# Transformer block: gated linear attention, indexed sparse attention, routed expert MLP

A Trainium2 kernel in Tile, and a series of changes to it. Each change is traced through the code, then its result is given.

The kernel normalises eight tiles of 128 rows into `hnh` and `hnl`, a high and a low part, and `mm3` builds a projection from three matmuls per block of the contraction. The linear attention keeps one state per chunk of 64 rows in four rotating `sns` slots, which `keys_values` writes and `queries` reads. A second attention chooses columns by index scores, takes a softmax with its extreme subtracted, transposes the weights in `ptrans` and sums in `values`; gated branches, `w_out` and an expert stage follow. Many SBUF buffers are fixed kilobyte ranges of one tile `G`, cut out by `V`, and PSUM tiles come from the tags A, B and C with 2, 3 and 1 slots. The framework tracks each overlapping access in program order and places the semaphores, so what a read finds in a reused range follows from where the code writes the call.

## The inputs

The reference program's inputs, by name, type and shape:

~~~text
x: float32 [1, 1024, 1024]
g_mix: float32 [1, 1024]
w_in: float32 [1, 1024, 5432]
w_alpha2: float32 [1, 16, 256]
b_alpha: float32 [1, 256]
g_gla: float32 [1, 128]
w_br_gla: float32 [1, 512, 1024]
g_q: float32 [1, 64]
g_k: float32 [1, 64]
rel_bias: float32 [32, 8]
w_br_att: float32 [1, 512, 1024]
w_out: float32 [1, 1024, 1024]
g_ffn: float32 [1, 1024]
w_rg: float32 [1, 1024, 4]
b_rg: float32 [1, 4]
w_re: float32 [1, 1024, 32]
b_re: float32 [1, 32]
w_gate: float32 [1, 32, 1024, 128]
w_up: float32 [1, 32, 1024, 128]
w_down: float32 [1, 32, 128, 1024]
~~~

## The kernel

This version passes the check below. Parts that the changes do not touch are left out, as marked.

~~~python
import math
from contextlib import ExitStack
import numpy as np
import concourse.bass as bass
import concourse.tile as tile
from concourse import mybir
from concourse.bass import ds
from concourse._compat import with_exitstack
F32 = mybir.dt.float32
F32R = mybir.dt.float32r
BF16 = mybir.dt.bfloat16
I32 = mybir.dt.int32
AF = mybir.ActivationFunctionType
ALU = mybir.AluOpType
AX = mybir.AxisListType
PSUM = bass.MemoryType.PSUM
DRAM = bass.MemoryType.DRAM
SCHED = mybir.DependencyInfo(mybir.DependencyClass.NoSync, mybir.DependencyReason.SCHED_ONLY)
SYNC = mybir.DependencyInfo(mybir.DependencyClass.Sync, mybir.DependencyReason.SCHED_ONLY)
P = 128
G_KB, Q1_KB, TOP_KB = 92, 64, 51.5
T = 1024
D = 1024
NT = T // P
KT = D // P
H = 8
EPS = 1e-6
NEG = -1e30
SENT = -3.0e38
R = 96
OOB = 1 << 20
NE = 32
NB = 10
SLOTS = (NB + 1) * R
C_QA, C_KA, C_VA, C_RA, C_ALR = 0, 256, 512, 1024, 1536
C_QB, C_KB, C_VB, C_QI, C_GA, C_GB = 1552, 2064, 2576, 3088, 3384, 4408
def _bucket(rel):
    n = np.abs(rel)
    nf = np.maximum(n, 1).astype(np.float32)
    large = 8 + (np.log(nf / np.float32(8)) / np.float32(math.log(16.0)) * np.float32(8)).astype(np.int32)
    large = np.minimum(large, 15)
    return np.where(rel > 0, 16, 0) + np.where(n < 8, n, large)
_COLS = [("ident", P), ("suf", P), ("lt", P), ("ones", P), ("cmask", P), ("ind2", 2), ("iota_e", NE),
         ("tok", NT), ("tie8", 8), ("tie4", 4), ("thr", NB), ("pid", 1)]
_OFF = {}
# ... lines 46 to 49 left out
C_W = _o
def _constants():
    c = np.zeros((P, C_W), np.float32)
    p = np.arange(P)
    def put(name, v):
        o, w = _OFF[name]
        c[:, o:o + w] = v
# ... lines 57 to 72 left out
    oh[:, 512 + NE * NB:] = np.tile(np.arange(NB) + 1, NE)[None, :]
# ... lines 74 to 79 left out
def block_kernel(ctx, tc, x, g_mix, w_in, w_alpha2, b_alpha, g_gla, w_br_gla, g_q, g_k, rel_bias, w_br_att,
# ... lines 81 to 86 left out
    sb = ctx.enter_context(tc.tile_pool(name="sb", bufs=1))
    psA = ctx.enter_context(tc.tile_pool(name="psA", bufs=2, space=PSUM))
    psB = ctx.enter_context(tc.tile_pool(name="psB", bufs=3, space=PSUM))
    psC = ctx.enter_context(tc.tile_pool(name="psC", bufs=1, space=PSUM))
    drp = ctx.enter_context(tc.tile_pool(name="drp", bufs=1, space=DRAM))
    G = sb.tile([P, G_KB * 256], F32, name="G")
    q1s = ctx.enter_context(ExitStack())
    Q1 = q1s.enter_context(tc.tile_pool(name="q1", bufs=1, reuse_waits="tile")).tile([P, Q1_KB * 256], F32R, name="Q1")
    def V(kb, n, dt=F32):
        o = int(kb * 256)
        assert o + n <= G_KB * 256
        a = G[:, o:o + n]
        return a if dt is F32 else a.bitcast(dt)
    def Q(kb, n):
        return Q1[:, int(kb * 256):int(kb * 256) + n]
    phase = ctx.enter_context(ExitStack())
    def new_phase(name):
        phase.close()
        return phase.enter_context(tc.tile_pool(name=name, bufs=1, reuse_waits="tile"))
    def dump(name, ap):
        if name in dbg:
            nc.sync.dma_start(dbg[name], ap)
    def bankA(name):
        return psA.tile([P, 2, 512], F32, tag="A", name=name)
    def bankB(name):
        return psB.tile([P, 512], F32, tag="B", name=name)
    def bankC(name):
        return psC.tile([P, 512], F32, tag="C", name=name)
    def f(ap):
        return ap.bitcast(F32)
    cc = V(0, C_W)
    gmix = V(81, 1024)
    xts = [V(o, 1024) for o in (39, 43, 12, 16, 20, 24)]
    def load_x(i, eng):
        eng.dma_start(xts[i % 6], x[i * P:(i + 1) * P, :])
    load_x(0, nc.sync)
    nc.sync.dma_start(gmix, g_mix.to_broadcast([P, D]))
    nc.sync.dma_start(cc, cst)
    def C(name):
        o, w = _OFF[name]
        return cc[:, o:o + w]
    ident = C("ident")
    co = [C_W]
    def small(n, dt=F32):
        o = co[0]
        co[0] += n
        assert co[0] <= 12 * 256, co[0]
        a = G[:, o:o + n]
        return a if dt is F32 else a.bitcast(dt)
    sm_i = {}
    def ring(name, n, bufs):
        if name not in sm_i:
            sm_i[name] = [[small(n) for _ in range(bufs)], 0]
        r = sm_i[name]
        r[1] += 1
        return r[0][(r[1] - 1) % bufs]
    epsc, onec, bigc = small(1), small(1), small(1)
    nc.gpsimd.memset(epsc, EPS)
    nc.gpsimd.memset(onec, 1.0)
    nc.gpsimd.memset(bigc, 3e38)
    MAGIC = 0x5F3759DF
    def rsqrt(dst, ss, n, w):
        v, t, r = (ring(f"{k}_{w}", w, 2) for k in ("nv", "nt", "nr"))
        nc.vector.tensor_scalar(v, ss, 1.0 / n, EPS, op0=ALU.mult, op1=ALU.add)
        nc.vector.tensor_scalar(r.bitcast(I32), v.bitcast(I32), 1, None, op0=ALU.logical_shift_right)
        nc.vector.tensor_scalar(r.bitcast(I32), r.bitcast(I32), -1.0, float(MAGIC), op0=ALU.mult, op1=ALU.add)
        for k in range(3):
            nc.vector.tensor_mul(t, r, r)
            nc.vector.scalar_tensor_tensor(t, t, -0.5, v, op0=ALU.mult, op1=ALU.mult)
            nc.vector.scalar_tensor_tensor(dst if k == 2 else r, t, 1.5, r, op0=ALU.add, op1=ALU.mult)
    nc.scalar.preload_act_table_set("natural_log_exp_and_others")
    def rstd_of(dst, ss, n):
        nc.scalar.activation(dst, ss, AF.Ln, scale=1.0 / n, bias=epsc)
        nc.scalar.activation(dst, dst, AF.Exp, scale=-0.5)
    Q2t = new_phase("top1").tile([P, 32 * 256], F32R, name="Q2")
    side = ctx.enter_context(ExitStack())
    def new_side(name):
        side.close()
        return side.enter_context(tc.tile_pool(name=name, bufs=1, side="right", reuse_waits="tile"))
    def Q2(kb, n):
        return Q2t[:, int(kb * 256):int(kb * 256) + n]
    hnh = Q(0, 8192).rearrange("p (k t) -> p k t", k=KT)
    hnl = Q(32, 8192).rearrange("p (k t) -> p k t", k=KT)
    def wchunk(raw, hi, lo, kt, n, parts, eng=None):
        r3, hi, lo = (t.rearrange("p (k c) -> p k c", k=kt) for t in (raw, hi, lo))
        c0 = 0
        for src, w in parts:
            nc.sync.dma_start(r3[:, :, c0:c0 + w], src.rearrange("(k p) c -> p k c", p=P))
            c0 += w
        nc.scalar.activation(hi, r3, AF.Copy)
        (eng or nc.vector).tensor_sub(lo, r3, f(hi))
        return hi, lo
    def mm3(o, kt, lh, ll, rh, rl):
        seq = []
        for k in range(kt):
            seq += [(lh(k), rh(k)), (lh(k), rl(k)), (ll(k), rh(k))]
        for i, (a, b) in enumerate(seq):
            nc.tensor.matmul(o, a, b, start=(i == 0), stop=(i == len(seq) - 1))
    def tcproj(o, i, wh, wl, c0, n):
        s = slice(i * P, (i + 1) * P)
        mm3(o, KT, lambda k: hnh[:, k, s], lambda k: hnl[:, k, s],
            lambda k: wh[:, k, c0:c0 + n], lambda k: wl[:, k, c0:c0 + n])
    wslot = [0]
    def next_w(kt, n, parts):
        b = 16 * (wslot[0] % 2)
        wslot[0] += 1
        eng = nc.gpsimd if wslot[0] > 8 else None
        return wchunk(V(29, kt * n), Q2(b, kt * n), Q2(b + 8, kt * n), kt, n, parts, eng)
    IW = 312
    s1 = new_side("side1")
    KL = 5
    rawi, wih = (t.rearrange("p (k c) -> p k c", k=KT) for t in (V(29, KT * IW), Q2(0, KT * IW)))
    wils = [t.rearrange("p (k c) -> p k c", c=IW) for t in (Q2(9.75, KL * IW), s1.tile([P, (KT - KL) * IW], F32R, name="wil")[:, :])]
    for k0 in (0, 4):
        ks = slice(k0, k0 + 4)
        for c0, w, o in ((C_QI, 296, 0), (C_ALR, 16, 296)):
            nc.sync.dma_start(rawi[:, ks, o:o + w], w_in[:, c0:c0 + w].rearrange("(k p) c -> p k c", p=P)[:, ks])
        if k0 == 0:
            load_x(1, nc.sync)
    for i in range(2, 6):
        load_x(i, nc.sync)
    def split_wi(k0, k1):
        nc.scalar.activation(wih[:, k0:k1], rawi[:, k0:k1], AF.Copy)
        for m, (b0, b1) in enumerate(((k0, min(k1, KL)), (max(k0, KL), k1))):
            if b0 < b1:
                nc.vector.tensor_sub(wils[m][:, b0 - KL * m:b1 - KL * m], rawi[:, b0:b1], f(wih[:, b0:b1]))
    wslot[0] = 1
    wa = small(256)
# ... lines 215 to 220 left out
    nc.sync.dma_start(ggl, g_gla.rearrange("a d -> d a"))
    nc.vector.tensor_scalar(gq8, gq8, 0.125, None, op0=ALU.mult)
    nc.vector.tensor_scalar(ggl, ggl, 0.5, None, op0=ALU.mult)
    wisc = small(NT * 8).rearrange("p (i h) -> p i h", i=NT)
    qir = V(59, 1536).rearrange("p (i c) -> p i c", i=NT - 2)
    kist = s1.tile([P, 1024], F32R, name="kist")[:, :]
    qst = [s1.tile([P, 1024], F32R, name=f"qs{j}") for j in range(2)]
    alrT = V(55, 1024)
    Et = V(65, 2048).rearrange("p (i c) -> p i c", i=NT)
    qT = V(73, 2048).rearrange("p (a t) -> p a t", a=2)
    dec = small(32).rearrange("p (a c) -> p a c", a=2)
    def norm_x(i):
        ts_ = slice(i * P, (i + 1) * P)
        xt = xts[i % 6]
        xs = V(47 + 4 * (i % 2), 1024)
        ss = ring("ss", 1, 2)
        nc.scalar.activation(xs, xt, AF.Square, accum_out=ss)
        rs = ring("rs", 1, 2)
        rstd_of(rs, ss, D)
        nc.vector.scalar_tensor_tensor(xs, xt, rs, gmix, op0=ALU.mult, op1=ALU.mult)
        if i < 2:
            load_x(i + 6, nc.gpsimd)
        pt = bankA(f"xT{i}")
        ptf = pt.rearrange("p a (b t) -> p (a b) t", b=4)
        for k in range(KT):
            nc.tensor.transpose(ptf[:, k, :], xs[:, k * P:(k + 1) * P], ident)
        if i == 0:
            split_wi(0, 4)
        nc.scalar.activation(hnh[:, :, ts_], ptf, AF.Copy)
        nc.vector.tensor_sub(hnl[:, :, ts_], ptf, f(hnh[:, :, ts_]))
    norm_x(0)
    split_wi(4, 8)
    norm_x(1)
    for i in range(NT):
        ts_ = slice(i * P, (i + 1) * P)
        if i + 2 < NT:
            norm_x(i + 2)
        pp = bankB(f"pidx{i}")
        mm3(pp[:, :IW], KT, lambda k: hnh[:, k, ts_], lambda k: hnl[:, k, ts_],
            lambda k: wih[:, k, :], lambda k: wils[k // KL][:, k % KL, :])
        if i >= 2:
            nc.scalar.activation(qir[:, i - 2, :], pp[:, :256], AF.Copy)
            nc.vector.tensor_scalar(wisc[:, i, :], pp[:, 288:296], 8 ** -0.5 * 32 ** -0.5, None, op0=ALU.mult)
        ka = ring("ka", 145, 2)
        nc.vector.tensor_copy(ka[:, 0:P].rearrange("p (j d) -> p j d", j=4),
                              pp[:, 256:288][:, None, :].to_broadcast([P, 4, 32]))
        nc.vector.tensor_copy(ka[:, P:P + 16], pp[:, 296:312])
        nc.gpsimd.memset(ka[:, P + 16:P + 17], 1.0)
        p2 = bankC(f"pka{i}")
        nc.tensor.transpose(p2[:, 0:P], ka[:, 0:P], ident)
        nc.tensor.transpose(p2[0:17, P:2 * P], ka[:, P:P + 17], ident)
        nc.vector.tensor_copy(kist[:, ts_], p2[:, 0:P])
        for j in (1, 3):
            q = slice(32 * j, 32 * j + 32)
            nc.vector.tensor_sub(kist[q, ts_], p2[q, 0:P], f(kist[q, ts_]))
        nc.vector.tensor_copy(alrT[:17, ts_], p2[0:17, P:2 * P])
# ... lines 277 to 288 left out
        nc.scalar.activation(Et[:, i, :], pr[:, :256], AF.Exp, scale=1.0 / 16)
        nc.scalar.activation(dec[:, :, 2 * i:2 * i + 2], pr[:, 256:260].rearrange("p (a c) -> p a c", a=2), AF.Exp,
                             scale=1.0 / 16)
    sc = {}
# ... lines 293 to 297 left out
    for i in range(2, NT):
        W = (i + 1) * P
        qd = V(39 + 4 * (i % 2), 1024)
        nc.gpsimd.tensor_copy(qd.rearrange("p (h j d) -> p h j d", h=H, j=4),
                              qir[:, i - 2, :].rearrange("p (h d) -> p h d", h=H)[:, :, None, :].to_broadcast([P, H, 4, 32]))
        pq = bankA(f"pq{i}").rearrange("p a (b t) -> p (a b) t", b=4)
        for h in range(H):
# ... lines 305 to 307 left out
        nc.vector.tensor_sub(qs[64:], pq[64:], f(qs[64:]))
        npc = 1 if W <= 512 else 2
        wp = W // npc
        scv = sc[i].rearrange("p (a w) -> p a w", a=npc)
        for h in range(H):
# ... lines 313 to 318 left out
            if h == 0:
                nc.vector.tensor_scalar(scv, rl, wisc[:, i, 0:1], None, op0=ALU.mult)
            else:
                nc.vector.scalar_tensor_tensor(scv, rl, wisc[:, i, h:h + 1], scv, op0=ALU.mult, op1=ALU.add)
        nc.gpsimd.memset(sc[i][:64, W - 64:], NEG)
        dump(f"sc{i}", sc[i])
    if stop == "idx":
# ... lines 326 to 332 left out
    for a in range(2):
        for th in range(2):
            pp = bankB(f"pqa{a}{th}")
            cs, t2 = slice(a * P, (a + 1) * P), slice(th * 512, th * 512 + 512)
            mm3(pp, KT, lambda k: wh[:, k, cs], lambda k: wl[:, k, cs], lambda k: hnh[:, k, t2], lambda k: hnl[:, k, t2])
            nc.scalar.activation(qT[:, a, t2], pp, AF.Copy, scale=0.125)
    vo = V(39, 4096).rearrange("p (i c) -> p i c", i=NT)
    sns = [V(55 + j, 256) for j in range(4)]
    nc.gpsimd.memset(sns[3], 0.0)
    us, osss = {}, {}
    def keys_values(i):
        pu = bankA(f"pu{i}")[:, :, :256].rearrange("p s (a d) -> p s a d", a=2)
        for s in range(2):
            r64 = slice(64 * s, 64 * s + 64)
            for h in range(4):
                a, hh = divmod(h, 2)
                nc.tensor.matmul(pu[64 * hh:64 * hh + 64, s, a, :], Et[r64, i, h * 64:(h + 1) * 64],
                                 vo[r64, i, h * P:(h + 1) * P], start=True, stop=True)
        us[i] = V((63, 90)[i % 2], 512).rearrange("p (s a d) -> p s a d", s=2, a=2)
        nc.scalar.activation(us[i], pu, AF.Copy)
        for s in range(2):
            c = 2 * i + s
            new, old = (sns[m % 4].rearrange("p (a d) -> p a d", a=2) for m in (c, c + 3))
            nc.gpsimd.tensor_mul(new, old, dec[:, :, c:c + 1].to_broadcast([P, 2, P]))
            nc.gpsimd.tensor_add(new, new, us[i][:, s])
    def queries(i):
        po = bankA(f"po{i}")
        pov = po[:, :, :256].rearrange("p b (a d) -> p a b d", a=2)
        for s in range(2):
            c = 2 * i + s
            for h in range(4):
                a, hh = divmod(h, 2)
                d64 = slice(64 * hh, 64 * hh + 64)
                nc.tensor.matmul(po[64 * s:64 * s + 64, hh, a * P:(a + 1) * P], qT[d64, a, c * 64:(c + 1) * 64],
                                 sns[c % 4][d64, a * P:(a + 1) * P], start=True, stop=True)
        if i % 4 == 0:
            osss[0] = ring("oss", 16, 2).rearrange("p (i h) -> p i h", i=4)
        oss = osss[0]
        for h in range(4):
            a, hh = divmod(h, 2)
            jk = V(81 + 0.5 * (4 * (i % 2) + h), P)
            nc.scalar.activation(jk, po[:, hh, a * P:(a + 1) * P], AF.Square, accum_out=oss[:, i % 4, h:h + 1])
        nc.scalar.activation(vo[:, i, :].rearrange("p (a b d) -> p a b d", a=2, b=2), pov, AF.Copy)
        if i % 4 == 3:
            rs = ring("rs16", 16, 2)
            rsqrt(rs, oss.rearrange("p i h -> p (i h)"), 128, 16)
            for j in range(4):
                v4 = vo[:, i - 3 + j, :].rearrange("p (h d) -> p h d", h=4)
                nc.vector.tensor_mul(v4, v4, rs[:, 4 * j:4 * j + 4, None].to_broadcast([P, 4, P]))
    for a in range(2):
        wh, wl = next_w(KT, 256, [(w_in[:, C_VA + 256 * a:C_VA + 256 * a + 256], 256)])
        for i in range(NT):
            pp = bankB(f"pv{a}{i}")
            tcproj(pp[:, :256], i, wh, wl, 0, 256)
            nc.scalar.activation(vo[:, i, a * 256:(a + 1) * 256], pp[:, :256], AF.Copy)
            if a == 1:
                if i >= 1 + 1:
                    queries(i - 1 - 1)
                if i >= 1:
                    keys_values(i - 1)
    for i in range(NT, NT + 1 + 1):
        if i == NT:
            keys_values(i - 1)
        queries(i - 1 - 1)
    oTd = drp.tile([512, T], F32, name="oTd")
    def to_T(i):
        pt = bankC(f"poT{i}").rearrange("p (h t) -> p h t", h=4)
        for h in range(4):
            nc.tensor.transpose(pt[:, h, :], vo[:, i, h * P:(h + 1) * P], ident)
        ot = V(59 + 2 * (i % 2), 512).rearrange("p (h t) -> p h t", h=4)
        nc.scalar.activation(ot, pt, AF.Copy, scale=ggl)
        nc.sync.dma_start(oTd.rearrange("(h d) t -> d h t", h=4)[:, :, i * P:(i + 1) * P], ot)
    nr = 0
    for a in range(2):
        wh, wl = next_w(KT, 256, [(w_in[:, C_RA + 256 * a:C_RA + 256 * a + 256], 256)])
        for i in range(NT):
            pp = bankB(f"pra{a}{i}")
            tcproj(pp[:, :256], i, wh, wl, 0, 256)
            th = V(85 + nr % 2, 256)
            t2 = V(87 + nr % 2, 256)
            nr += 1
            nc.scalar.activation(th, pp[:, :256], AF.Tanh, scale=0.5)
            nc.scalar.activation(t2, pp[:, :256], AF.Copy)
            nc.vector.scalar_tensor_tensor(t2, th, 1.0, t2, op0=ALU.add, op1=ALU.mult)
            vv = vo[:, i, a * 256:(a + 1) * 256]
            nc.gpsimd.tensor_mul(vv, vv, t2)
            if a == 1 and i >= 3:
                to_T(i - 3)
    for i in range(NT - 3, NT):
        to_T(i)
    dump("oT", oTd.rearrange("(h d) t -> d h t", h=4))
    if stop == "gla":
        return
    rb = small(8)
    nc.sync.dma_start(rb[:32], rel_bias)
    ohs = V(89, 384)
    nc.sync.dma_start(ohs[:32], onehot[:32, :384])
    pl = bankC("plut")
    nc.tensor.matmul(pl[:8, :384], rb[:32, :8], ohs[:32, :384], start=True, stop=True)
    lut = V(90.5, 384)
    nc.vector.tensor_copy(lut[:8], pl[:8, :384])
    lutd = drp.tile([8, 384], F32, name="lutd")
    nc.sync.dma_start(lutd, lut[:8])
    s2 = new_side("side2")
    Tb = s2.tile([P, 2048], F32, name="Tb").rearrange("p (h s) -> p h s", h=H)
    rb2 = s2.tile([P, 1024], F32, name="rbc")[:, :]
    rbct = [rb2[:, :512], rb2[:, 512:]]
    sm7 = s2.tile([P, 7 * 256], F32, name="sm7")[:, :]
    sm0 = bands = [sm7[:, 256 * j:256 * j + 256] for j in range(7)]
    gd = [drp.tile([D, T], F32, name=f"gd{g}") for g in range(2)]
    ng = 0
    for g, c0 in ((0, C_GA), (1, C_GB)):
        for c4 in range(4):
            if (g, c4) == (0, 2):
# ... lines 447 to 453 left out
                for j in range(4):
                    pf = bankB(f"pflip{j}")
                    nc.tensor.matmul(pf, flip, bandt[j // 2][:, 512 * (j % 2):512 * (j % 2) + 512], start=True, stop=True)
                    nc.scalar.activation(Tb[:, 2 * j:2 * j + 2, :], pf.rearrange("p (h s) -> p h s", h=2), AF.Copy)
                nc.vector.tensor_tensor(Tb[:, :, P:], Tb[:, :, P:], C("cmask")[:, None, :].to_broadcast([P, H, P]), op=ALU.add)
                dump("Tb", Tb)
            wh, wl = next_w(KT, 256, [(w_in[:, c0 + 256 * c4:c0 + 256 * c4 + 256], 256)])
            for a in range(2):
                pg = bankA(f"pg{g}{c4}{a}")
                cs = slice(a * P, (a + 1) * P)
                for th in range(2):
                    t2 = slice(th * 512, th * 512 + 512)
                    mm3(pg[:, th, :], KT, lambda k: wh[:, k, cs], lambda k: wl[:, k, cs],
                        lambda k: hnh[:, k, t2], lambda k: hnl[:, k, t2])
# ... lines 468 to 477 left out
    atf = kf.rearrange("p i (a t) -> p i a t", a=4)
    lohi = (slice(0, 64), slice(64, P))
    def prep(i):
        ts_ = slice(i * P, (i + 1) * P)
        for src, g8, isk in ((kf, gk8, True), (qf, gq8, False)):
            pk = bankB(f"p{'k' if isk else 'q'}T{i}").rearrange("p (a t) -> p a t", a=4)
            for a in range(4):
                nc.tensor.transpose(pk[:, a, :], src[:, i, a * P:(a + 1) * P], ident)
            for j, r in enumerate(lohi):
                if isk:
                    hi, hi2, lo = kst[:64, j::2, ts_], None, kst[64:, j::2, ts_]
                else:
                    hi, hi2, lo = qhh[i][:64, j::2, :], qhh[i][64:, j::2, :], qlo[i][:64, j::2, :]
                nc.scalar.activation(hi, pk[r], AF.Copy, scale=g8[r])
                if hi2 is not None:
                    nc.scalar.activation(hi2, pk[r], AF.Copy, scale=g8[r])
                nc.vector.scalar_tensor_tensor(lo, pk[r], g8[:64], f(hi), op0=ALU.mult, op1=ALU.subtract)
    cnt = {"sm": 0, "sm0": 0, "band": 2, "pt": 0}
    def nxt(name, tiles):
        cnt[name] += 1
        return tiles[(cnt[name] - 1) % len(tiles)]
    rs8s, sms, pavs, pLs = {}, {}, {}, {}
    def logits(i, h):
        W = (i + 1) * P
        nb = min(W, 256)
        n1 = W - nb
        pieces = {640: [(0, 0, 384), (1, 384, 256)]}.get(W, [(0, 0, min(W, 512))] + ([(1, 512, W - 512)] if W > 512 else []))
        band = Tb[:, h, 256 - nb:]
        if i >= 2:
            band = nxt("band", bands)
            nc.gpsimd.tensor_tensor(band, Tb[:, h, :], sc[i][:, n1:], op=ALU.add)
        if W > 512:
            pS = bankA(f"pL{i}_{h}")
        else:
            if h % 2 == 0:
                pLs[i] = bankA(f"pL{i}_{h}")
# ... lines 514 to 517 left out
        sf = pS.rearrange("p a b -> p (a b)")
        sm = nxt("sm", smt) if i > 1 else nxt("sm0", sm0)
        sms[i, h] = sm
        nm = ring("nm", 2, 4)
        b0 = 512 if W == 640 else n1
        if n1:
            nc.vector.tensor_tensor_reduce(out=sm[:, :n1], in0=sf[:, :n1], in1=sc[i][:, :n1], scale=-1.0, scalar=bigc,
                                           op0=ALU.add, op1=ALU.min, accum_out=nm[:, 0:1])
        nc.vector.tensor_tensor_reduce(out=sm[:, n1:W], in0=sf[:, b0:b0 + nb], in1=band, scale=-1.0,
                                       scalar=nm[:, 0:1] if n1 else bigc, op0=ALU.add, op1=ALU.min,
                                       accum_out=nm[:, 1:2])
        if i not in rs8s:
            rs8s[i] = ring("rs8", 8, 2)
        nc.scalar.activation(sm[:, :W], sm[:, :W], AF.Exp, scale=-1.0, bias=nm[:, 1:2], accum_out=rs8s[i][:, h:h + 1])
    def ptrans(i, h):
        PT = nxt("pt", PTt).rearrange("p (b t) -> p b t", t=P)
        sm = sms.pop((i, h))
        for b0 in range(0, i + 1, 4):
            n = min(4, i + 1 - b0)
            pt = bankB(f"pPT{i}_{h}_{b0}").rearrange("p (b t) -> p b t", b=4)
            for b in range(n):
                nc.tensor.transpose(pt[:, b, :], sm[:, (b0 + b) * P:(b0 + b + 1) * P], ident)
            if (b0 // 4 + h) % 2:
                nc.scalar.activation(PT[:, b0:b0 + n, :], pt[:, :n, :], AF.Copy)
            else:
                nc.vector.tensor_copy(PT[:, b0:b0 + n, :], pt[:, :n, :])
        return PT
    def values(i, hp, PTs):
        if hp == 0:
            pavs[i] = bankC(f"pav{i}").rearrange("p (a t) -> p a t", a=4)
        for b in range(i + 1):
            for hh in range(2):
                h = 2 * hp + hh
                nc.tensor.matmul(pavs[i][64 * hh:64 * hh + 64, hp, :], vf[:, b, h * 64:(h + 1) * 64], PTs[hh][:, b, :],
                                 start=(b == 0), stop=(b == i))
        if hp < 3:
            return
        at = atf[:, i]
        nc.scalar.activation(at, pavs[i], AF.Copy)
        rec = ring("rec8", 8, 2)
        nc.vector.reciprocal(rec, rs8s[i])
        rbc = rbct[i % 2]
        nc.vector.tensor_copy(rbc.rearrange("p (h d) -> p h d", h=H), rec[:, :, None].to_broadcast([P, H, 64]))
        prb = bankB(f"prb{i}").rearrange("p (a t) -> p a t", a=4)
        for a in range(4):
# ... lines 563 to 566 left out
    def step():
# ... lines 568 to 578 left out
        late.append((i, hp, PTs))
        if hp == 1 and 1 <= i < NT - 1:
            prep(i + 1)
    nj = 0
    for dst, c0 in ((kf, C_KB), (qf, C_QB)):
        for a in range(2):
# ... lines 585 to 598 left out
            d4 = dst[:, :, a * 256:(a + 1) * 256].rearrange("p i (h d) -> p i h d", h=4)
            nc.vector.tensor_mul(d4, d4, rs.rearrange("p (i h) -> p i h", i=NT)[:, :, :, None].to_broadcast([P, NT, 4, 64]))
    wv = [next_w(KT, 256, [(w_in[:, C_VB + 256 * a:C_VB + 256 * a + 256], 256)]) for a in range(2)]
    for m, (a, i) in enumerate((a, i) for g in ((0, 1, 2), (3, 4), (5, 6), (7,)) for a in range(2) for i in g):
# ... lines 603 to 616 left out
    for i in range(2, NT):
        for r in range(32):
            m8 = ring("m8", 8, 2)
            nc.vector.max(out=m8, in_=sc[i])
            nc.vector.match_replace(out=sc[i], in_to_replace=m8, in_values=sc[i], imm_value=SENT)
        nc.vector.tensor_scalar(sc[i], sc[i], SENT, NEG, op0=ALU.not_equal, op1=ALU.mult)
        dump(f"mk{i}", sc[i])
    if stop == "sel":
        return
    p3 = new_phase("top2")
    smt = [p3.tile([P, 1024], F32, name=f"sm{j}")[:, :] for j in range(6)]
    cnt["pt"] = 2
    PTt[2:] = [V(87, 1024)] + [p3.tile([P, 1024], F32, name=f"PT{j}")[:, :] for j in range(2)]
# ... lines 630 to 638 left out
    wbt = [p4.tile([P, 2048], F32R, name=f"wb{j}") for j in range(2)]
    atht = p4.tile([P, 4096], F32R, name="ath")
    atlt = p4.tile([P, 4096], F32R, name="atl")
# ... lines 642 to 648 left out
    woh, wol = ([Q(o, 4096).rearrange("p (k c) -> p k c", k=KT) for o in oo] for oo in ((16, 0), (32, 48)))
    mxt = [V(76 + 4 * i if i < 4 else 44 + 4 * i, 1024).rearrange("p (k t) -> p k t", k=KT) for i in range(NT)]
    mxhalf = [V(o, 4096).rearrange("p (i k t) -> p i k t", i=4, k=KT) for o in (76, 60)]
    nw = 0
    ngt = 0
    ntm = 0
    for g in range(2):
        bh, bl, wsrc = ((oTh, oTl, w_br_gla), (ath, atl, w_br_att))[g]
        for c4 in range(4):
            wh, wl = wchunk(V(12 + 4 * (nw % 2), 1024), wbt[nw % 2][:, :1024], wbt[nw % 2][:, 1024:], 4, 256, [(wsrc[:, 256 * c4:256 * c4 + 256], 256)])
            nw += 1
            if nw == 1:
                for i in range(NT):
                    th, ts_ = i // 4, slice(i % 4 * P, i % 4 * P + P)
                    nc.scalar.activation(ath[:, :, th, ts_], atf[:, i], AF.Copy)
                    nc.vector.tensor_sub(atl[:, :, th, ts_], atf[:, i], f(ath[:, :, th, ts_]))
            for a in range(2):
                ct = 2 * c4 + a
                cs = slice(a * P, (a + 1) * P)
                tg = V((20, 29, 33)[ngt % 3], 1024)
                ngt += 1
                nc.sync.dma_start(tg, gd[g][ct * P:(ct + 1) * P, :])
                for th in range(2):
                    t2 = slice(th * 512, th * 512 + 512)
                    pp = bankB(f"py{g}{ct}{th}")
                    mm3(pp, 4, lambda k: wh[:, k, cs], lambda k: wl[:, k, cs], lambda k: bh[:, k, th, :], lambda k: bl[:, k, th, :])
                    m = mxhalf[th][:, :, ct, :]
                    pp4, tg4 = (t.rearrange("p (i t) -> p i t", i=4) for t in (pp[:, :], tg[:, t2]))
                    if g == 0:
                        nc.vector.scalar_tensor_tensor(m, tg4, 1.0, pp4, op0=ALU.add, op1=ALU.mult)
                    else:
                        tm = V(24.5 + 2 * (ntm % 2), 512).rearrange("p (i t) -> p i t", i=4)
                        ntm += 1
                        nc.vector.scalar_tensor_tensor(tm, tg4, 1.0, pp4, op0=ALU.add, op1=ALU.mult)
                        nc.gpsimd.tensor_add(m, m, tm)
            if g == 1:
                hf, cs = c4 // 2, slice(256 * (c4 % 2), 256 * (c4 % 2) + 256)
                raw = V((37, 45)[c4 % 2], 2048).rearrange("p (k c) -> p k c", k=KT)
                nc.sync.dma_start(raw, w_out[:, 256 * c4:256 * c4 + 256].rearrange("(k p) c -> p k c", p=P))
# ... lines 688 to 690 left out
    xp = ctx.enter_context(tc.tile_pool(name="xp", bufs=1, side="right", reuse_waits="tile"))
    raws = [(t[:, :2048], t[:, 2048:]) for t in [xp.tile([P, 3072], F32, name="rawx")]]
    p5s = ctx.enter_context(ExitStack())
    p5 = p5s.enter_context(tc.tile_pool(name="top4", bufs=1, side="right", reuse_waits="tile"))
    mh, ml = ([p5.tile([P, 1024], F32R, name=f"{n}{j}").rearrange("p (k t) -> p k t", k=KT) for j in range(2)] for n in ("mh", "ml"))
    x1t = [p5.tile([P, 1024], F32, name=f"x1{j}")[:, :] for j in range(3)]
    h2t = [V(53, 1024), p5.tile([P, 1024], F32, name="h2b")[:, :]]
    hTt = p5.tile([P, 1024], F32, name="hT")
    tab = drp.tile([SLOTS * NE, 2], I32, name="tab")
    n = SLOTS * NE * 2 // P
    pre = V(16, n, I32)
    nc.gpsimd.memset(pre[:, 0:n:2], OOB)
    nc.gpsimd.memset(pre[:, 1:n:2], 0)
    nc.sync.dma_start(tab.rearrange("(p r) w -> p (r w)", p=P), pre)
    gffn = V(12, 1024)
# ... lines 706 to 708 left out
    nc.sync.dma_start(wr[:, :, 4:36], w_re[0].rearrange("(k p) c -> p k c", p=P))
    nc.sync.dma_start(br[:, 0:4], b_rg.to_broadcast([P, 4]))
    nc.sync.dma_start(br[:, 4:36], b_re.to_broadcast([P, 32]))
    gT = small(KT)
    nc.sync.dma_start(gT, g_ffn.rearrange("a (k p) -> p (a k)", p=P))
    nc.vector.tensor_mul(wr, wr, gT[:, :, None].to_broadcast([P, KT, 36]))
    lg = V(22.05, NT * 36).rearrange("p (i c) -> p i c", i=NT)
    nc.sync.dma_start(gffn, g_ffn.to_broadcast([P, D]))
    h2d = drp.tile([T, D], F32, name="h2d")
    moe = Moe(nc, tc, V, C, bankA, bankB, bankC, drp, h2d, out, lg, tab, onehot, w_gate, w_up, w_down, ident, raws)
    def split_mix(i):
        nc.scalar.activation(mh[i % 2], mxt[i], AF.Copy)
        nc.vector.tensor_sub(ml[i % 2], mxt[i], f(mh[i % 2]))
        nc.sync.dma_start(x1t[i % 3], x[i * P:(i + 1) * P, :])
    pws = {}
    def project(i, hf):
        if hf == 0:
            pws[i] = bankA(f"pw{i}")
        mm3(pws[i][:, hf, :], KT, lambda k: mh[i % 2][:, k, :], lambda k: ml[i % 2][:, k, :],
            lambda k: woh[hf][:, k, :], lambda k: wol[hf][:, k, :])
    def norm_route(i):
        ts_ = slice(i * P, (i + 1) * P)
        x1, h2 = x1t[i % 3], h2t[i % 2]
        hT = hTt.rearrange("p (k t) -> p k t", k=KT)
# ... lines 733 to 753 left out
        def rows(late=None):
            q = nc.vector.scalar_tensor_tensor(h2, x1, rs, gffn, op0=ALU.mult, op1=ALU.mult)
            if late:
                after(q, late)
            nc.gpsimd.dma_start(h2d[ts_, :], h2)
        return rows
    def after(late, early):
        tc.add_manual_dep(late.ins, early.ins.name, SCHED, reason="order of issue")
# ... lines 762 to 778 left out
    vp = phase.enter_context(tc.tile_pool(name="vp", bufs=1, reuse_waits="tile"))
# ... lines 780 to 787 left out
    vp2 = p5s.enter_context(tc.tile_pool(name="vp2", bufs=1, side="right", reuse_waits="tile"))
# ... lines 789 to 792 left out
class Moe:
# ... lines 794 to 809 left out
    def keep(self, m):
        a = self.V(self.ko / 256, m)
        self.ko += m
        assert self.ko <= 20.75 * 256
        return a
    def load(self, j, wg=None, wu=None, wd=None, late=None):
# ... lines 816 to 822 left out
        if late:
            self.tc.add_manual_dep(q.ins, late.ins.name, SYNC, reason="the tokens' rows come first")
# ... lines 825 to 827 left out
    def route(self, i0, i1, early=None):
# ... lines 829 to 833 left out
        def big(*shape):
            m = int(np.prod(shape))
            a = V(bo[0] / 256, m)
            bo[0] += m
            assert bo[0] <= end
            if len(shape) == 1:
                return a
            names = "abcd"[:len(shape)]
            return a.rearrange(f"p ({' '.join(names)}) -> p {' '.join(names)}",
                               **{names[j]: shape[j] for j in range(len(shape))})
        def bc(ap, shape):
            return ap.to_broadcast(shape)
# ... lines 846 to 848 left out
        def first_max(dst, src, tie, w, m):
            nc.vector.tensor_reduce(m, src, axis=AX.X, op=ALU.max)
            nc.vector.tensor_tensor(dst, src, bc(m[:, :, None], [P, n, w]), op=ALU.is_equal)
            nc.vector.tensor_mul(dst, dst, bc(tie[:, None, :], [P, n, w]))
            nc.vector.tensor_reduce(tt, dst, axis=AX.X, op=ALU.max)
            nc.vector.tensor_tensor(dst, dst, bc(tt[:, :, None], [P, n, w]), op=ALU.is_equal)
# ... lines 855 to 872 left out
        for i in range(n):
            s = slice(i * NE, (i + 1) * NE)
            q = nc.tensor.matmul(pp[:, s], C("lt"), cnf[:, i, :], start=True, stop=False)
            if early:
                self.tc.add_manual_dep(q.ins, early.ins.name, SCHED, reason="order of issue")
# ... lines 878 to 909 left out
    def finish_routing(self, dump):
# ... lines 911 to 916 left out
        def big(m):
            o[0] += m
            assert o[0] <= 18.5 * 256
            return V(o[0] / 256 - m / 256, m)
# ... lines 921 to 938 left out
        lstd = self.drp.tile([P, 4], I32, name="lstd")
# ... lines 940 to 943 left out
    def begin(self, vp):
        n0 = len(self.raws)
        self.raws += [(t[:, :2048], t[:, 2048:]) for t in [vp.tile([P, 3072], F32, name=f"raw{j}") for j in range(3)]]
        for j in range(n0, len(self.raws)):
            self.load(j)
        self.XG = [vp.tile([P, 1024], F32, name=f"xg{j}")[:, :] for j in range(4)]
        for t in self.XG:
            self.nc.gpsimd.memset(t, 0.0)
    def run(self, vp, stop):
        nc, tc, V, ident = self.nc, self.tc, self.V, self.ident
        NR, XG = len(self.raws), self.XG
        AC = [V(o, 1024) for o in (68, 72, 53, 12)][:4]
        HD = [V(57 + 1.5 * j, 384) for j in range(2)]
        WG, XT = ([[vp.tile([P, m], F32R, name=f"{nm}{j}{q}")[:, :] for q in "hl"] for j in range(2)]
                  for nm, m in (("wg", 2048), ("xt", KT * R)))
        def split(j, raw, late=False):
            hi, lo = WG[j % 2]
            for n in range(2):
                s = slice(1024 * n, 1024 * n + 1024)
                nc.scalar.activation(hi[:, s], raw[0][:, s], AF.Copy)
                q = nc.vector.tensor_sub(lo[:, s], raw[0][:, s], hi[:, s].bitcast(F32))
                if late:
                    tc.add_manual_dep(q.ins, self.routed.ins.name, SCHED, reason="routing first")
        def mm3(o, pairs):
            seq = [q for (lh, ll), (rh, rl) in pairs for q in ((lh, rh), (lh, rl), (ll, rh))]
            for i, (a, b) in enumerate(seq):
                nc.tensor.matmul(o, a, b, start=(i == 0), stop=(i == len(seq) - 1))
        done = {}
        def gather_x(j, idx):
            return nc.gpsimd.indirect_dma_start(out=XG[j % 4][:R], out_offset=None, in_=self.h2d,
                                         in_offset=bass.IndirectOffsetOnAxis(ap=idx, axis=0),
                                         bounds_check=T - 1, oob_is_err=False)
        def xpose(j):
            pt = self.bankA(f"pxg{j}").rearrange("p a (b t) -> p (a b) t", b=4)
            xg = XG[j % 4]
            for k in range(KT):
                nc.tensor.transpose(pt[:, k, :R], xg[:R, k * P:(k + 1) * P], ident[:R, :R])
            xh, xl = (t.rearrange("p (k t) -> p k t", k=KT) for t in XT[j % 2])
            nc.scalar.activation(xh, pt[:, :, :R], AF.Copy)
            nc.vector.tensor_sub(xl, pt[:, :, :R], xh.bitcast(F32))
        def gate_up(j):
            w = [t.rearrange("p (k c) -> p k c", k=KT) for t in WG[j % 2]]
            x = [t.rearrange("p (k t) -> p k t", k=KT) for t in XT[j % 2]]
            pg = self.bankB(f"pgu{j}")
            mm3(pg[:R, :256], [([t[:, k, :] for t in x], [t[:, k, :] for t in w]) for k in range(KT)])
            th, hd = HD[j % 2][:, 0:P], HD[j % 2][:, P:2 * P]
            nc.scalar.activation(th[:R], pg[:R, :P], AF.Tanh, scale=0.5)
            nc.vector.scalar_tensor_tensor(hd[:R], th[:R], 1.0, pg[:R, :P], op0=ALU.add, op1=ALU.mult)
            nc.vector.tensor_mul(hd[:R], hd[:R], pg[:R, P:256])
        def hid_T(j):
            hd, hT = HD[j % 2][:, P:2 * P], HD[j % 2][:, 2 * P:3 * P]
            ph = self.bankC(f"phd{j}")
            nc.tensor.transpose(ph[:, :R], hd[:R], ident[:R, :R])
            nc.scalar.activation(hT[:, :R], ph[:, :R], AF.Copy)
        def down(j, raw, wgt):
            hT = HD[j % 2][:, 2 * P:3 * P]
            for half in range(2):
                py = self.bankB(f"py{j}{half}")
                s = slice(512 * half, 512 * half + 512)
                nc.tensor.matmul(py[:R], hT[:, :R], raw[1][:, s], start=True, stop=True)
                av = AC[j % 4][:R, s]
                if half:
                    nc.scalar.activation(av, py[:R], AF.Copy, scale=wgt)
                else:
                    nc.vector.tensor_scalar(av, py[:R], wgt, None, op0=ALU.mult)
        def scatter(j, idx):
            return nc.gpsimd.indirect_dma_start(out=self.out, out_offset=bass.IndirectOffsetOnAxis(ap=idx, axis=0),
                                                in_=AC[j % 4][:R], in_offset=None, bounds_check=T - 1, oob_is_err=False,
                                                compute_op=ALU.add)
        def apart(a, g):
            for q in range(4):
                if q != g:
                    for b in done.get(q, []):
                        tc.declare_no_dep(a.ins, b.ins, reason="tokens of another group")
            done.setdefault(g, []).append(a)
# ... lines 1019 to 1062 left out
_INS = ['x', 'g_mix', 'w_in', 'w_alpha2', 'b_alpha', 'g_gla', 'w_br_gla', 'g_q', 'g_k', 'rel_bias', 'w_br_att', 'w_out',
        'g_ffn', 'w_rg', 'b_rg', 'w_re', 'b_re', 'w_gate', 'w_up', 'w_down']
_OUTS = [((1, 1024, 1024), 'float32')]
def kernel(**inputs):
# ... lines 1067 to 1074 left out
    for name, a in feeds:
        arrays[f"in_{name}_dram"] = a
        args.append(nc.dram_tensor(f"in_{name}_dram", a.shape, _mybir.dt.from_np(a.dtype), kind="ExternalInput").ap())
    for i, (shape, dtype) in enumerate(_OUTS):
        dt = _mybir.dt.from_np(np.dtype(dtype))
        args.append(nc.dram_tensor(f"out_{i}_dram", shape, dt, kind="ExternalOutput").ap())
# ... lines 1081 to 1086 left out
~~~

## The check

Each version is built for the chip and then run in the instruction-level simulator with its race detector on. The run must end, and the outputs must be finite and agree with the reference within bounds. A version can fail by a data race (a PSUM bank conflict among them), a semaphore race, a deadlock, NaN or inf, wrong values, a read of memory that it has not written, or a refusal by the build. The simulator fills memory that was never written with NaN and refuses most reads of bytes that still belong to an earlier tile. Tile gives a tile its slot at its first write; tiles of one tag take their slots in the order in which the code first writes them, while other ready work may be reordered; a deadlock over slots is found when the kernel is built.

## Change 1, to the kernel above

~~~diff
--- before.py
+++ after.py
@@ -386,14 +386,14 @@
             tcproj(pp[:, :256], i, wh, wl, 0, 256)
             nc.scalar.activation(vo[:, i, a * 256:(a + 1) * 256], pp[:, :256], AF.Copy)
             if a == 1:
-                if i >= 1 + 1:
-                    queries(i - 1 - 1)
+                if i >= 2 + 1:
+                    queries(i - 2 - 1)
                 if i >= 1:
                     keys_values(i - 1)
-    for i in range(NT, NT + 1 + 1):
+    for i in range(NT, NT + 2 + 1):
         if i == NT:
             keys_values(i - 1)
-        queries(i - 1 - 1)
+        queries(i - 2 - 1)
     oTd = drp.tile([512, T], F32, name="oTd")
     def to_T(i):
         pt = bankC(f"poT{i}").rearrange("p (h t) -> p h t", h=4)
~~~

The change makes each call of `queries` trail `keys_values` by one more iteration and lengthens the closing loop by one pass to match. Two things are to be checked: whether `queries` runs exactly once for every tile from 0 to `NT - 1`, and whether the two `sns` slots that each `queries` call reads still hold that tile's states, in the main loop and in the closing loop.

With `if i >= 2 + 1:` the main loop calls `queries(i - 2 - 1)` for i = 3 to 7, which is tiles 0 to 4. `range(NT, NT + 2 + 1)` gives i = 8, 9 and 10, which is tiles 5, 6 and 7. Each tile is served once.

State c lies in `sns[c % 4]`, and `keys_values(i)` writes c = 2i and 2i + 1. In the main loop `queries(i - 2 - 1)` stands before `keys_values(i - 1)`. The newest states are then 2i - 4 and 2i - 3, while 2i - 6 and 2i - 5 are read: four consecutive numbers in four slots, so nothing is lost there.

The closing loop has the opposite order. At i = 8 `keys_values(i - 1)` comes first and writes states 14 and 15 into slots 2 and 3. `queries(5)` then wants states 10 and 11, which also lie in slots 2 and 3. The tracked dependence puts its matmuls after the overwrite, so there is no race, but tile 5's queries multiply tile 7's states and its `vo` rows are wrong.

Verdict: it gives wrong values.

Result: the version gave wrong values.

~~~text
output 0 (1, 1024, 1024): relative error 3.154e-01 (under 2e-2 is asked for); farthest at (0, 695, 158): -4.041234970092773 for 2.4507641792297363
~~~

## Change 2, to the kernel above

~~~diff
--- before.py
+++ after.py
@@ -416,9 +416,9 @@
             nc.vector.scalar_tensor_tensor(t2, th, 1.0, t2, op0=ALU.add, op1=ALU.mult)
             vv = vo[:, i, a * 256:(a + 1) * 256]
             nc.gpsimd.tensor_mul(vv, vv, t2)
-            if a == 1 and i >= 3:
-                to_T(i - 3)
-    for i in range(NT - 3, NT):
+            if a == 1 and i >= 2:
+                to_T(i - 2)
+    for i in range(NT - 2, NT):
         to_T(i)
     dump("oT", oTd.rearrange("(h d) t -> d h t", h=4))
     if stop == "gla":
~~~

The change calls `to_T` two iterations behind the gating of `vo` instead of three, and starts the closing loop at `NT - 2`. Two things are to be checked: whether both column halves of a tile's `vo` are gated before `to_T` transposes them, and whether the main and closing loops together call `to_T` exactly once for every tile.

The pass with `a` = 0 multiplies `vo[:, i, 0:256]` for all eight tiles before the pass with `a` = 1 begins. In that second pass iteration i issues `nc.gpsimd.tensor_mul(vv, vv, t2)` on columns 256 to 511 of tile i, and `to_T(i - 2)` stands after it. The upper half of tile i - 2 was multiplied two iterations earlier. Both products therefore precede the four transposes in program order. The transposes read the same bytes of `G`, so each waits for the GpSimd products, and both halves are gated.

The main loop calls `to_T(i - 2)` for i = 2 to 7, which is tiles 0 to 5, and `range(NT - 2, NT)` adds 6 and 7. All eight column blocks of `oTd` are stored once. `ot` alternates between kilobytes 59 and 61, and its next writer waits for the earlier store. `bankC` has one slot, freed by the Scalar copy; each `to_T` needs only work issued before it, so no circle of waits can form.

Verdict: it passes the check.

Result: the version passed the check.

## Change 3, on top of change 2

~~~diff
--- before.py
+++ after.py
@@ -352,9 +352,10 @@
         nc.scalar.activation(us[i], pu, AF.Copy)
         for s in range(2):
             c = 2 * i + s
-            new, old = (sns[m % 4].rearrange("p (a d) -> p a d", a=2) for m in (c, c + 3))
-            nc.gpsimd.tensor_mul(new, old, dec[:, :, c:c + 1].to_broadcast([P, 2, P]))
-            nc.gpsimd.tensor_add(new, new, us[i][:, s])
+            for a in range(2):
+                da = slice(a * P, (a + 1) * P)
+                nc.vector.scalar_tensor_tensor(sns[c % 4][:, da], sns[(c + 3) % 4][:, da], dec[:, a, c:c + 1], us[i][:, s, a, :],
+                                               op0=ALU.mult, op1=ALU.add)
     def queries(i):
         po = bankA(f"po{i}")
         pov = po[:, :, :256].rearrange("p b (a d) -> p a b d", a=2)
@@ -537,7 +538,7 @@
             pt = bankB(f"pPT{i}_{h}_{b0}").rearrange("p (b t) -> p b t", b=4)
             for b in range(n):
                 nc.tensor.transpose(pt[:, b, :], sm[:, (b0 + b) * P:(b0 + b + 1) * P], ident)
-            if (b0 // 4 + h) % 2:
+            if (b0 == 0 if i >= 4 else h % 2):
                 nc.scalar.activation(PT[:, b0:b0 + n, :], pt[:, :n, :], AF.Copy)
             else:
                 nc.vector.tensor_copy(PT[:, b0:b0 + n, :], pt[:, :n, :])
~~~

The change computes each `sns` update with two Vector `scalar_tensor_tensor` calls instead of a GpSimd multiply and add, and picks the engine for `PT` copies by a new condition. Two things are to be checked: whether each call pairs the previous state with the `dec` column and `us` slice of its `a` and `c`, and whether every `PT` block is copied by exactly one engine for every `i`.

`dec` is viewed as [P, 2, 16], so `dec[:, a, c:c + 1]` is one scalar per partition for half `a` of chunk c = 2i + s. `da` cuts 128 of the 256 state columns, and `us[i][:, s, a, :]` is the matching 128-column product. Each call forms old times decay plus product, and a = 0 and 1 cover the state. The old slot `(c + 3) % 4` is state c - 1; for c = 0 it is `sns[3]`, set to zero before. The overwritten state c - 4 belongs to tile i - 2, whose `queries` call stands earlier. Both tensor inputs start at partition 0, so the hang over quadrants in the Trainium skill's "VectorE: DVE Perf Modes" does not arise, and the framework's wait orders consecutive Vector updates.

In `ptrans`, i >= 4 gives `b0` = 0 and 4: Scalar copies the first group, Vector the second. For i < 4 only `b0` = 0 exists, and `h % 2` picks one engine. Either branch writes `PT[:, b0:b0 + n, :]` with n = `min(4, i + 1 - b0)`, so blocks 0 to i, all that `values` reads, are filled once.

Verdict: it passes the check.

Result: the version passed the check.

## Change 4, on top of change 3

~~~diff
--- before.py
+++ after.py
@@ -238,8 +238,6 @@
         rs = ring("rs", 1, 2)
         rstd_of(rs, ss, D)
         nc.vector.scalar_tensor_tensor(xs, xt, rs, gmix, op0=ALU.mult, op1=ALU.mult)
-        if i < 2:
-            load_x(i + 6, nc.gpsimd)
         pt = bankA(f"xT{i}")
         ptf = pt.rearrange("p a (b t) -> p (a b) t", b=4)
         for k in range(KT):
@@ -538,7 +536,7 @@
             pt = bankB(f"pPT{i}_{h}_{b0}").rearrange("p (b t) -> p b t", b=4)
             for b in range(n):
                 nc.tensor.transpose(pt[:, b, :], sm[:, (b0 + b) * P:(b0 + b + 1) * P], ident)
-            if (b0 == 0 if i >= 4 else h % 2):
+            if (b0 // 4 + h) % 2:
                 nc.scalar.activation(PT[:, b0:b0 + n, :], pt[:, :n, :], AF.Copy)
             else:
                 nc.vector.tensor_copy(PT[:, b0:b0 + n, :], pt[:, :n, :])
~~~

The change removes the `load_x(i + 6, nc.gpsimd)` call from `norm_x` and restores the earlier alternation of engines for the copies in `ptrans`. Two things are to be checked: whether `xts[i % 6]` holds the rows of tile `i` when `norm_x(i)` reads it, for every `i` below `NT`, and whether either branch in `ptrans` fills every `PT` block that `values` reads.

`xts` has six slots, and tile i uses `xts[i % 6]`. `load_x(0, nc.sync)`, `load_x(1, nc.sync)` and the loop over `range(2, 6)` put tiles 0 to 5 into slots 0 to 5. In the version it starts from, `load_x(i + 6, nc.gpsimd)` in `norm_x(0)` and `norm_x(1)` refilled slots 0 and 1 with tiles 6 and 7; the diff deletes that call. The loop still calls `norm_x(i + 2)` up to `norm_x(7)`. So `norm_x(6)` reads rows 0 to 127 from `xts[0]`, and `norm_x(7)` reads rows 128 to 255 from `xts[1]`. These bytes are written and finite, so nothing is refused and no NaN appears.

In `ptrans` `(b0 // 4 + h) % 2` selects Scalar or Vector, and either one copies the same n blocks into `PT[:, b0:b0 + n, :]`. Blocks 0 to i are filled, which is what `values` reads, so this place holds.

Columns 768 to 1023 of `hnh` and `hnl` carry the wrong tokens, and every projection taken from them gives wrong values for the last two tiles.

Verdict: it gives wrong values.

Result: the version gave wrong values.

~~~text
output 0 (1, 1024, 1024): relative error 5.207e-01 (under 2e-2 is asked for); farthest at (0, 928, 384): 3.84145188331604 for -4.293665409088135
~~~
